# A change to a kernel

A Trainium2 kernel in Tile. Each change is traced through the code before it is run; then its result is given, and at the end why.

## The inputs

From the reference program:

~~~python
D_MODEL = 1024
BATCH = 1
SEQ = 1024
DEPTH = 1
N_HEADS_A = 4
HEAD_QK = 64
HEAD_V = 2 * HEAD_QK
ATTN_WIDTH = N_HEADS_A * HEAD_V
Q_BLOCK = 128
CONV_WIDTH = 512
CONV_KERNEL = 31
Q_COLS = N_HEADS_A * 2 * HEAD_QK
K_COLS = N_HEADS_A * 2 * HEAD_QK
V_COLS = ATTN_WIDTH
GLU_COLS = 2 * CONV_WIDTH
GATE_COLS = 2 * D_MODEL
IN_COLS = Q_COLS + K_COLS + V_COLS + GLU_COLS + GATE_COLS
D_FF = ((8 * D_MODEL + 3 * 256 - 1) // (3 * 256)) * 256
N_BUCKETS = 32
MAX_EXACT = 16
MAX_DISTANCE = 128
EPS = 1e-6
NEG_INF = -1e30
kernel_name = 'hybrid_diffattn_conformer_adaln_block'
_first_inputs = setup_inputs
_narrow_inputs = setup_inputs
~~~

The reference program's inputs, by name, type and shape:

~~~text
x: float32 [1, 1024, 1024]
c: float32 [1, 1024]
w_ada: float32 [1, 1024, 6144]
b_ada: float32 [1, 6144]
norm1_g: float32 [1, 1024]
norm2_g: float32 [1, 1024]
final_g: float32 [1024]
w_in: float32 [1, 1024, 4608]
lambda_q1: float32 [1, 64]
lambda_k1: float32 [1, 64]
lambda_q2: float32 [1, 64]
lambda_k2: float32 [1, 64]
rel_bias: float32 [32, 4]
attn_sub_g: float32 [1, 128]
w_o_attn: float32 [1, 512, 1024]
conv_w: float32 [1, 31, 512]
conv_b: float32 [1, 512]
conv_ln_g: float32 [1, 512]
conv_ln_b: float32 [1, 512]
w_o_conv: float32 [1, 512, 1024]
b_o_conv: float32 [1, 1024]
w_out: float32 [1, 1024, 1024]
w_ffn_in: float32 [1, 1024, 5632]
w_ffn_out: float32 [1, 2816, 1024]
~~~

## The kernel

This version passes the check below. Parts that the changes do not touch are left out, as marked.

~~~python
import math
from contextlib import ExitStack
from functools import partial
import concourse.bass as bass
import concourse.tile as tile
from concourse import mybir
from concourse.masks import make_identity
from concourse._compat import with_exitstack
F32 = mybir.dt.float32
F32R = mybir.dt.float32r
AF = mybir.ActivationFunctionType
ALU = mybir.AluOpType
# ... lines 13 to 15 left out
D = 1024
KD = D // P
KH = KD // 2
# ... lines 19 to 23 left out
NFF = DFF // P
# ... lines 25 to 27 left out
HB = 512
# ... lines 29 to 81 left out
O_CB = 72
O_LNG = 76
# ... lines 84 to 89 left out
def tile_hybrid_block(ctx: ExitStack, tc: tile.TileContext, xT, vecs, cvec, lamv, relb, bsel, bmask, jrev,
# ... lines 91 to 110 left out
    V, A, T, G = Engine(nc.vector), Engine(nc.scalar), Engine(nc.tensor), nc.gpsimd
# ... lines 112 to 115 left out
    wp = ctx.enter_context(tc.tile_pool(name="wp", bufs=2))
    tp = ctx.enter_context(tc.tile_pool(name="tp", bufs=4))
    sp = ctx.enter_context(tc.tile_pool(name="sp", bufs=NSLOT))
    dp = ctx.enter_context(tc.tile_pool(name="dp", bufs=1, space=bass.MemoryType.DRAM))
    def slot(name, dt=F32):
        return sp.tile([P, S], dt, tag="s4", name=name)
    def t2(name, dt=F32):
        return tp.tile([P, HB], dt, tag="t2", name=name)
# ... lines 124 to 128 left out
    def hf_sl(hf):
        return slice(hf * HB, (hf + 1) * HB)
    def split_hi(dst, src, scale=1.0):
        return A.activation(dst, src, AF.Copy, scale=scale)
    def split(hi, lo, src):
        split_hi(hi, src)
        V.tensor_tensor(out=lo, in0=src, in1=hi.bitcast(F32), op=ALU.subtract)
    def modulate(hi, lo, tmp, x, rstd, scale, shift):
        V.scalar_tensor_tensor(out=tmp, in0=x, scalar=scale, in1=rstd, op0=ALU.mult, op1=ALU.mult)
        A.activation(hi, tmp, AF.Identity, bias=shift)
        V.scalar_tensor_tensor(out=lo, in0=tmp, scalar=shift, in1=hi.bitcast(F32), op0=ALU.add, op1=ALU.subtract)
    class Weights:
        def __init__(self, src, n, name):
            self.src, self.n, self.name = src, n, name
        def load(self):
            self.raw = wp.tile([P, D], F32, tag="wraw", name=f"wr_{self.name}")
            if len(self.src.shape) == 3:
                k = self.src.shape[0]
                nc.sync.dma_start(self.raw[:, :self.n].rearrange("p (a n) -> p a n", a=k),
                                  self.src.rearrange("a p n -> p a n"))
            else:
                nc.sync.dma_start(self.raw[:, :self.n], self.src)
        def high(self):
            self.hi = wp.tile([P, D], F32R, tag="whi", name=f"wh_{self.name}")
            split_hi(self.hi[:, :self.n], self.raw[:, :self.n])
        def low(self):
            self.lo = wp.tile([P, D], F32R, tag="wlo", name=f"wl_{self.name}")
            V.tensor_tensor(out=self.lo[:, :self.n], in0=self.raw[:, :self.n], in1=self.hi.bitcast(F32)[:, :self.n],
                            op=ALU.subtract)
# ... lines 158 to 175 left out
    def sum_squares(st, m, src, n=KD, dve=False, one=False):
        sq = t2("sq")[:, 0:st.shape[-1]]
        if dve:
            last = V.tensor_tensor(out=sq, in0=src, in1=src, op=ALU.mult)
        else:
            last = A.activation(sq, src, AF.Square)
# ... lines 182 to 190 left out
    def rstd_from(pss, scale, after=None, new=None):
        if after is not None:
            table("natural_log", after)
        rs = []
        for ps in pss:
            r = (new or t2)("rstd")[:, 0:ps.shape[-1]]
            rs.append(r)
            lns = A.activation(r, ps, AF.Ln, bias=eps, scale=scale)
        with tc.issue_after(lns.ins):
            for r in rs:
                A.activation(r, r, AF.Exp, scale=-0.5)
        return rs
    def col(g, k):
        return cols[:, g * KD + k:g * KD + k + 1]
    def ada_sum(g, k, ch, run=lambda f, *a, **kw: f(*a, **kw)):
        i = g * KD + k
        run(V.tensor_tensor_reduce, out=ch, in0=ch, in1=crow, scale=1.0, scalar=bada[:, i:i + 1], op0=ALU.mult,
            op1=ALU.add, accum_out=col(g, k))
# ... lines 209 to 213 left out
    def ada_fetch(pool, tag, bufs=1):
# ... lines 215 to 229 left out
    def conv_steps(p, n):
        cv.append(u[p])
        cw = O_CW + p * CONV
        bias = vec[:, O_CB + p:O_CB + p + 1]
        def tap(s):
            return vec[:, cw + CONV - 1 - s:cw + CONV - s]
        for a in range(S - n, -1, -n):
            src = u[p]
# ... lines 238 to 270 left out
    bsum = small[:, 12:12 + KH]
# ... lines 272 to 279 left out
        V.tensor_scalar(out=bada[:, g * KD:(g + 1) * KD], in0=bada[:, g * KD:(g + 1) * KD], scalar1=1.0, scalar2=None,
                        op0=ALU.add)
# ... lines 282 to 293 left out
        return psG.tile([P, HB], F32, tag="G", name=name)
    with tc.tile_pool(name="psS", bufs=2, space=bass.MemoryType.PSUM) as psS, \
            tc.tile_pool(name="psT", bufs=2, space=bass.MemoryType.PSUM) as psT:
        def bankT(name):
            return psT.tile([P, HB], F32, tag="T", name=name)
        def rms_stat(get, dve=False):
# ... lines 300 to 318 left out
        def evac_q(ps, qk, hf):
            hs = hf_sl(hf)
            for j in range(2):
                q = qk[0][j]
                split_hi(q[rows(j), hs], ps[rows(j)], -0.125)
                V.scalar_tensor_tensor(out=q[rows(1 - j), hs], in0=ps[rows(j)], scalar=-0.125,
                                       in1=q.bitcast(F32)[rows(j), hs], op0=ALU.mult, op1=ALU.subtract)
        def evac_k(ps, qk, hf):
            hs = hf_sl(hf)
            for j in range(2):
# ... lines 329 to 331 left out
                V.tensor_tensor(out=qk[2][j][rows(j), hs], in0=ps[rows(j)], in1=kd.bitcast(F32)[rows(j), hs],
                                op=ALU.subtract)
# ... lines 334 to 336 left out
        with tc.tile_pool(name="st", bufs=2) as st:
            def xtile(k, hf):
                t = st.tile([P, HB], F32, tag="xs", name=f"xs{k}", bufs=NXB)
                nc.sync.dma_start(t, xT[k][:, hf_sl(hf)])
                return t
            def ada_load(k):
                adas.append([])
                for g in range(2):
                    ch = st.tile([P, D], F32, tag="ada", name="adac", bufs=NAD)
                    nc.sync.dma_start(ch, w_ada[g, k])
                    adas[k].append(ch)
            def wv_load(k):
                wr = st.tile([P, D], F32, tag="wvr", name="wvr", bufs=NWV)
                nc.sync.dma_start(wr.rearrange("p (a n) -> p a n", a=2), w_v[k:k + 2].rearrange("a p n -> p a n"))
                return wr
            def wv_hi(k):
                wh = slot(f"wvh{k}", F32R)
                act(split_hi, wh, wvr[k // 2])
                wvh.extend([wh[:, 0:HB], wh[:, HB:S]])
                wvs.append(wh)
            def wv_lo(k):
                wl = slot(f"wvl{k}", F32R)
                vec_(V.tensor_tensor, out=wl, in0=wvr[k // 2], in1=wvs[k // 2].bitcast(F32), op=ALU.subtract)
                wvl.extend([wl[:, 0:HB], wl[:, HB:S]])
            def wqk_load():
                for j in range(2):
                    raw = wp.tile([P, D], F32, tag="wraw", name="wqk")
                    nc.sync.dma_start(raw, w_in[j * H])
                    wqr.append(raw)
            def wqk_split(j):
                hi = wp.tile([P, D], F32R, tag="whi", name="wqkh")
                lo = wp.tile([P, D], F32R, tag="wlo", name="wqkl")
                act(split_hi, hi, wqr[j])
                vec_(V.tensor_tensor, out=lo, in0=wqr[j], in1=hi.bitcast(F32), op=ALU.subtract)
                wqk.append((hi, lo))
# ... lines 372 to 375 left out
            wvr.append(wv_load(0))
# ... lines 377 to 382 left out
            for j in range(2):
                pe(T.matmul, bcs[j], ones[0:1, :], crow[0:1, hf_sl(j)], start=True, stop=True)
# ... lines 385 to 388 left out
            for k in range(KD):
                sq = t2("sq")
                sqs.append(sq)
                act(A.activation, sq, xs[k], AF.Square)
                if k in KS:
                    j = KS.index(k)
                    act(A.activation, crow[:, hf_sl(j)], bcs[j], AF.Silu)
                if 0 < k < KD - 1:
                    vec_(V.tensor_tensor, out=sqs[0], in0=sqs[0], in1=sq, op=ALU.add)
# ... lines 398 to 404 left out
            act(A.activation, r0, ps, AF.Ln, bias=eps, scale=1.0 / D)
            act(A.activation, r0, r0, AF.Exp, scale=-0.5)
# ... lines 407 to 410 left out
            hs = hf_sl(0)
            def xn(k):
                if k < KD:
                    vec_(V.tensor_tensor, out=xs[k], in0=xs[k], in1=r0, op=ALU.mult)
            def lo0(k):
                vec_(V.tensor_tensor, out=hlo[k][:, hs], in0=xs[k], in1=hhi[k].bitcast(F32)[:, hs], op=ALU.subtract)
# ... lines 417 to 421 left out
            for k in range(KD):
                act(A.activation, xs[k], xs[k], AF.Identity, bias=col(0, k), scale=col(1, k))
# ... lines 424 to 426 left out
                if k % 2 == 0 and k + 2 < KD:
                    wvr.append(wv_load(k + 2))
# ... lines 429 to 445 left out
                vt = [(slice(t * P, (t + 1) * P), vps[t // 2][:, hf_sl(t % 2)]) for t in range(4)]
# ... lines 447 to 453 left out
                for i in range(QS[k - 1] if k else 0, QS[k]):
                    ks = slice(i * P, (i + 1) * P)
                    for j, w in enumerate(wqk):
                        mm3(gps[j], w[0][:, ks], w[1][:, ks], hhi[i][:, 0:HB], hlo[i][:, 0:HB], i == 0, i == KD - 1)
                for i in range(len(xs1), X1[k]):
                    xs1.append(xtile(i, 1))
            vf.extend(slot(f"vf{h}") for h in range(H))
            for t in range(4):
                evac_v(vps[t // 2][:, hf_sl(t % 2)], t)
# ... lines 463 to 468 left out
            for k in range(KD):
                ks = slice(k * P, (k + 1) * P)
                for j, w in enumerate(wqk):
                    mm3(gps[j], w[0][:, ks], w[1][:, ks], hhi[k][:, HB:S], hlo[k][:, HB:S], k == 0, k == KD - 1)
                for t in range(4, 8):
                    tcs = slice(t * P, (t + 1) * P)
                    mm3(vps[t // 2 - 2][:, hf_sl(t % 2)], hhi[k][:, tcs], hlo[k][:, tcs], wvh[k], wvl[k],
# ... lines 476 to 478 left out
            for t in range(4, 8):
                evac_v(vps[t // 2 - 2][:, hf_sl(t % 2)], t)
# ... lines 481 to 486 left out
        for j in range(2):
            V.tensor_tensor(out=lt[:, 2 * j, :], in0=lt[:, 2 * j, :], in1=lt[:, 2 * j + 1, :], op=ALU.mult)
            V.tensor_reduce(out=le[:, j:j + 1], in_=lt[:, 2 * j, :], axis=AX.X, op=ALU.add)
        A.activation(le, le, AF.Exp)
        V.tensor_tensor(out=nlam, in0=le[:, 0:1], in1=le[:, 1:2], op=ALU.subtract)
        V.tensor_scalar(out=nlam, in0=nlam, scalar1=LAM_INIT, scalar2=-1.0, op0=ALU.add, op1=ALU.mult)
        V.tensor_scalar(out=g08, in0=vec[:, O_SUBG:O_SUBG + 1], scalar1=(1.0 - LAM_INIT) * 2.0 ** -32, scalar2=None,
                        op0=ALU.mult)
# ... lines 495 to 502 left out
        V.tensor_tensor(out=bm[:H, 0:384], in0=bps[:H, 0:384], in1=bm[:H, 0:384], op=ALU.add)
# ... lines 504 to 516 left out
        class Proj:
            def __init__(self, col, begin, evac):
                self.begin, self.evac = begin, evac
                self.w = Weights(w_in[col], D, f"in{col}")
            def step(self, s):
# ... lines 522 to 527 left out
                mm3(self.ps, self.w.hi[:, ks], self.w.lo[:, ks], hhi[k][:, hf_sl(hf)], hlo[k][:, hf_sl(hf)],
# ... lines 529 to 531 left out
        def copy_half(ps, t, hf):
            A.activation(t[:, hf_sl(hf)], ps, AF.Copy)
# ... lines 534 to 540 left out
        def k_proj(h):
            def begin():
                qks[h].extend(k_tiles(h))
                return qks[h]
            return Proj(H + h, begin, evac_k)
        def lin_proj(p):
            def begin():
                u.append(slot(f"u{p}"))
# ... lines 549 to 555 left out
        def ga_proj(m):
            def begin():
                y.append(slot(f"y{m}"))
# ... lines 559 to 561 left out
        for h in range(H):
            work.extend([lin_proj(h), gate_proj(h)])
            work.extend([q_proj(h + 1), k_proj(h + 1)] if h < H - 1 else [ga_proj(m) for m in range(NGA)])
        pos = [0, 0]
        def project(n):
            for _ in range(n):
# ... lines 568 to 570 left out
                if i + 1 < len(work):
                    nxt = work[i + 1].w
                    if s_ == WL[0]:
                        nxt.load()
                    if s_ == WL[1]:
                        nxt.high()
                    if s_ == WL[2]:
                        nxt.low()
                work[i].step(s_)
                pos[:] = (i, s_ + 1) if s_ < 2 * KD - 1 else (i + 1, 0)
        class Softmax:
            def __init__(self, h, i, qk):
                self.h, self.i, self.qk, self.n = h, i, qk, (i + 1) * P
                st = tp.tile([P, 16], F32, tag="mn", name="mn", bufs=4)
                self.mn, self.ls = st[:, 0:4], st[:, 4:6]
# ... lines 586 to 588 left out
            def scores(self, j, ps):
                q, kd, kl = self.qk[0][j], self.qk[1][j], self.qk[2][j]
                qs = slice(self.i * P, (self.i + 1) * P)
                for c0 in range(0, self.n, HB):
                    cs = slice(c0, min(self.n, c0 + HB))
                    T.matmul(ps[:, cs], q[:, qs], kd[:, cs], start=True, stop=False)
                    T.matmul(ps[:, cs], q[:, qs], kl[:, cs], start=False, stop=True)
            def softmax(self, j, ps, e):
                mn, n, w0 = self.mn, self.n, self.w0
                init = mn[:, 2 + j:3 + j] if self.i >= 2 else 3.0e38
                V.tensor_tensor_reduce(out=ps[:, w0:n], in0=ps[:, w0:n], in1=self.bw, scale=1.0, scalar=init,
                                       op0=ALU.add, op1=ALU.min, accum_out=mn[:, j:j + 1])
                A.activation(e[:, :n], ps[:, :n], AF.Exp, bias=mn[:, j:j + 1], scale=-1.0,
                             accum_out=self.ls[:, j:j + 1])
            def run(self, j):
                mn, w0 = self.mn, self.w0
                if self.n > HB:
# ... lines 606 to 610 left out
                    self.es.append(e)
                elif j == 0:
                    pt = psS.tile([P, S], F32, tag="S", name="sc")
                    et = wt.tile([P, S], F32, tag="e", name="e", bufs=4)
                    pss = [pt[:, hf_sl(j)] for j in range(2)]
                    self.es = [et[:, hf_sl(j)] for j in range(2)]
# ... lines 617 to 623 left out
        def weights(es, ls, n):
            V.reciprocal(ls, ls)
            if n >= E2A:
                V.tensor_tensor(out=ls[:, 1:2], in0=ls[:, 1:2], in1=nlam, op=ALU.mult)
                A.activation(es[1][:, :n], es[1][:, :n], AF.Copy, scale=ls[:, 1:2])
            else:
                V.tensor_scalar(out=es[1][:, :n], in0=es[1][:, :n], scalar1=ls[:, 1:2], scalar2=nlam, op0=ALU.mult,
                                op1=ALU.mult)
            V.scalar_tensor_tensor(out=es[0][:, :n], in0=es[0][:, :n], scalar=ls[:, 0:1], in1=es[1][:, :n],
                                   op0=ALU.mult, op1=ALU.add)
            return es[0]
        def turn(jp, t, ws):
            last = t == jp
            wps = bankT("wps")
            for kb in (2 * t, 2 * t + 1):
                for qi in range(2):
# ... lines 640 to 642 left out
                    if last and kb == 2 * jp + 1:
                        c0 = 2 * P
                    T.transpose(wps[:, c0:c0 + P], ws[qi][:, kb * P:(kb + 1) * P], ident)
            n = 3 * P if last else 4 * P
            th, tl = (wt.tile([P, n], F32R, tag=f"wt{n}", name=nm, bufs=2 if last else 6) for nm in ("wth", "wtl"))
# ... lines 648 to 662 left out
        class Norm:
            sc = 2.0 ** (10 - 7 - 64)
            def __init__(self, h, hf):
                self.af = aT[h][:, hf_sl(hf)]
            def square(self):
                self.sq = t2("asq")
                A.activation(self.sq, self.af, AF.Square, scale=2.0 ** -5)
            def rsqrt(self):
# ... lines 671 to 673 left out
                A.activation(self.r, self.ps, AF.Ln, bias=eps64, scale=self.sc)
                A.activation(self.r, self.r, AF.Exp, scale=-0.5)
                self.last = A.activation(self.sq, self.r, AF.Square)
            def newton(self):
                V.scalar_tensor_tensor(out=self.sq, in0=self.ps, scalar=heps, in1=self.sq, op0=ALU.add, op1=ALU.mult)
                A.activation(self.sq, self.sq, AF.Copy, bias=1.5, scale=-0.5 * self.sc)
            def scale(self):
                V.tensor_tensor(out=self.r, in0=self.r, in1=self.sq, op=ALU.mult)
                V.scalar_tensor_tensor(out=self.r, in0=self.ps, scalar=SQ_MAX, in1=self.r, op0=ALU.is_lt, op1=ALU.mult)
                V.scalar_tensor_tensor(out=self.af, in0=self.af, scalar=g08, in1=self.r, op0=ALU.mult, op1=ALU.mult)
        conv_pool.append(wt)
# ... lines 685 to 687 left out
        for h in range(H):
            aT.append(slot(f"a{h}"))
            vh = slot(f"vh{h}", F32R)
            vl = slot(f"vl{h}", F32R)
# ... lines 692 to 702 left out
            def C_(n):
                if n and convs:
                    ntaps[0] += n
                    with tc.issue_after(V.last.ins):
# ... lines 707 to 714 left out
            def T_(jp, *ts):
                for t in ts:
                    tw.setdefault(jp, []).append(turn(jp, t, (wf[2 * jp], wf[2 * jp + 1])))
            def V_(jp):
                av_pair(h, jp, tw[jp], vh, vl)
            def W_(hf):
                split(vh[:, hf_sl(hf)], vl[:, hf_sl(hf)], vf[h][:, hf_sl(hf)])
            def Y_(hf, stage):
                if stage == 0:
                    nm[hf] = Norm(h, hf)
                (nm[hf].square, nm[hf].rsqrt, nm[hf].newton, nm[hf].scale)[stage]()
            def G_(stage):
                if stage == 0:
                    assert pos[0] > 4 * h + 1
                    with tc.issue_after(nm[0].last.ins):
# ... lines 730 to 732 left out
                else:
# ... lines 734 to 736 left out
                    G_.last = V.tensor_tensor(out=u[h], in0=u[h], in1=gts[h], op=ALU.mult)
                    if h < NCA:
                        convs.append(conv_steps(h, HB))
            steps = dict(F=F_, C=C_, S=S_, N=N_, T=T_, V=V_, W=W_, Y=Y_, G=G_)
            for x in PLAN[h].split():
                steps[x[0]](*[int(a) for a in x[1:].split(",")])
            gated = G_.last
# ... lines 744 to 746 left out
    with tc.tile_pool(name="ps2", bufs=6, space=bass.MemoryType.PSUM) as ps2, ExitStack() as fxs:
# ... lines 748 to 751 left out
        def bank(name):
            return ps2.tile([P, HB], F32, tag="B", name=name)
        conv_pool[0] = sx
        convs.extend(conv_steps(p, S) for p in range(NCA, NCV))
        class ConvNorm:
            def means(self):
# ... lines 758 to 760 left out
                for p in range(1, NCV):
                    V.tensor_tensor(out=acc, in0=cv[0] if p == 1 else acc, in1=cv[p], op=ALU.add)
                self.acc = acc
            def center(self):
                for hf in range(2):
                    ps = bankG("mu")
                    T.matmul(ps, ones, self.acc[:, hf_sl(hf)], start=True, stop=True)
                    mu = t2("mu")
                    A.activation(mu, ps, AF.Copy, scale=1.0 / (NCV * P))
                    for p in range(NCV):
                        cf = cv[p][:, hf_sl(hf)]
                        V.tensor_tensor(out=cf, in0=cf, in1=mu, op=ALU.subtract)
            def squares(self):
                self.sqs = []
                for hf in range(2):
                    for p in range(NCV):
                        sq = t2("csq")
                        self.last = A.activation(sq, cv[p][:, hf_sl(hf)], AF.Square)
                        if p:
                            V.tensor_tensor(out=self.sqs[hf], in0=self.sqs[hf], in1=sq, op=ALU.add)
                        else:
                            self.sqs.append(sq)
            def scales(self):
# ... lines 784 to 786 left out
                self.rs = rstd_from(pvs, 1.0 / (NCV * P), self.last)
            def finish(self):
                for p in range(NCV):
                    for hf in range(2):
                        cf = cv[p][:, hf_sl(hf)]
                        V.tensor_tensor(out=cf, in0=cf, in1=self.rs[hf], op=ALU.mult)
                for p in range(NCV):
                    ch, cl = slot(f"cvh{p}", F32R), slot(f"cvl{p}", F32R)
                    cacts.append((ch, cl))
                    A.activation(cv[p], cv[p], AF.Silu, bias=vec[:, O_LNB + p:O_LNB + p + 1],
                                 scale=vec[:, O_LNG + p:O_LNG + p + 1])
# ... lines 798 to 804 left out
        def ga(m, w, low):
            y.append(xslot(f"y{m}"))
            for hf in range(2):
                ps = (bankG if m == NGA else bank)("ga")
                gemm_half(ps, w, hacts, hf)
                A.activation(y[m][:, hf_sl(hf)], ps, AF.Sigmoid)
                advance(convs, CG[hf])
                if hf == 0:
                    low()
                    if m == NGA:
                        split_a(range(AS, H))
        def oa(m0, w, low):
            for i, m in enumerate((m0, m0 + 1)):
                for hf in range(2):
                    ps = bank("oa")
                    gemm_half(ps, [t[:, i * HB:(i + 1) * HB] for t in w], aacts, hf)
                    V.tensor_tensor(out=y[m][:, hf_sl(hf)], in0=ps, in1=y[m][:, hf_sl(hf)], op=ALU.mult)
                    advance(convs, CO[i])
                    if i == 0 and hf == 1:
                        low()
        def gc(m, w, low):
            sgcs.append(slot(f"sgc{m}"))
            for hf in range(2):
                f = stages.get((m, hf))
                if f == cn.finish:
                    low()
                    low = lambda: None
# ... lines 832 to 835 left out
                A.activation(sgcs[m][:, hf_sl(hf)], ps, AF.Sigmoid)
                advance(convs, CG[hf])
                if hf == 0:
                    low()
                ada_step(sx, AG[2 * m + hf], True)
        jobs = [(ga, m, Weights(w_in[GA + m], D, f"ga{m}")) for m in range(NGA, KD)]
        for m in range(0, KD, 2):
            i = [j[1] for j in jobs].index(m + 1) + 1
            jobs.insert(i + OAD if m + 2 < KD else len(jobs), (oa, m, Weights(w_oa[m:m + 2], D, f"oa{m}")))
        jobs.extend((gc, m, Weights(w_in[GA + KD + m], D, f"gc{m}")) for m in range(KD))
# ... lines 846 to 848 left out
        jobs[1][2].load()
        jobs[1][2].high()
        aacts = []
        def split_a(hs):
            for h in hs:
                aacts.append((slot(f"ah{h}", F32R), slot(f"al{h}", F32R)))
                split(*aacts[h], aT[h])
        split_a(range(AS))
        def run(jobs):
            for i, (job, m, w) in enumerate(jobs):
                nxt = jobs[i + 1] if i + 1 < len(jobs) else None
                if nxt and i:
                    nxt[2].load()
                    nxt[2].high()
                low = nxt[2].low if nxt else lambda: None
                if job == oc and m == 0:
                    in_order(OCH, (T, V))
                job(m, (w.hi, w.lo), low)
        yacts = []
        x1 = []
        h2acts = []
        def oc(m0, w, low):
            for i, m in enumerate((m0, m0 + 1)):
                yh = slot(f"yh{m}", F32R)
                yl = slot(f"yl{m}", F32R)
                yacts.append((yh, yl))
                for hf in range(2):
                    hs = hf_sl(hf)
                    sg = sgcs[m][:, hs]
                    ps = bank("oc")
                    gemm_half(ps, [t[:, i * HB:(i + 1) * HB] for t in w], cacts, hf)
                    V.scalar_tensor_tensor(out=sg, in0=ps, scalar=vec[:, O_BOC + m:O_BOC + m + 1],
                                           in1=sg, op0=ALU.add, op1=ALU.mult)
                    V.tensor_tensor(out=sg, in0=y[m][:, hs], in1=sg, op=ALU.add)
                    split(yh[:, hs], yl[:, hs], sg)
                    if i == 0 and hf == 1:
                        low()
                ada_step(sx, AO[m], OCH)
        class Norm2:
            def __init__(self, hf):
                self.hs = hf_sl(hf)
                self.one = hf == 0
            def add(self, m):
                self.sq = t2("sq")
                last = A.activation(self.sq, x1[m][:, self.hs], AF.Square)
                if m == 0:
                    self.acc = self.sq
                elif m < KD - 1 or self.one:
                    V.tensor_tensor(out=self.acc, in0=self.acc, in1=self.sq, op=ALU.add)
                if m == KD - 3:
                    self.last = last
            def stat(self):
                st = bankG("st2")
# ... lines 902 to 908 stand in the diff
            def shift(self, m):
                x = x1[m][:, self.hs]
                A.activation(x, x, AF.Identity, bias=col(3, m))
            def apply(self, m):
                self.scale(m)
                self.shift(m)
        norms = [Norm2(hf) for hf in range(2)]
        x1_d = dp.tile([KD, P, S], F32, name="x1_d")
        g_d = dp.tile([NFF, P, S], F32, name="g_d")
        gs_d = dp.tile([NST * 7, P, S], F32R, name="gs_d")
        acts = {}
        fx, ada_last = [], []
        def fslot(name, dt=F32):
            return fx[0].tile([P, S], dt, tag="raw", name=name, bufs=2)
        def act_block(name, j, src):
            t = slot(f"{name}_{j}", F32R)
            acts.setdefault(name, []).append(t)
            split(t[:, :HB], t[:, HB:], src)
        def apply0(m):
            norms[0].apply(m)
            act_block("A11" if m < KH else "A12", m % KH, x1[m][:, :HB])
        def wo(i, w, low):
            hf, m = divmod(i, KD)
            hs = hf_sl(hf)
            if i == 0:
                ada_step(None, len(ada_in), OCH)
                sxs.close()
                fx.append(fxs.enter_context(tc.tile_pool(name="fx", bufs=1)))
                for _ in range(2):
                    ada_fetch(fx[0], "raw", 2)
            if hf == 0:
                x1.append(slot(f"x1_{m}"))
                nc.sync.dma_start(x1[m], xT[m])
            low()
            ps = bank("wo")
            gemm_half(ps, w, yacts, hf)
            if i == KD + WS:
                norms[0].stat()
            V.scalar_tensor_tensor(out=x1[m][:, hs], in0=ps, scalar=col(2, m), in1=x1[m][:, hs],
                                   op0=ALU.mult, op1=ALU.add)
            G.dma_start(x1_d[m][:, hs], x1[m][:, hs])
            norms[hf].add(m)
            ada_step(fx[0], AW[hf][m], OCH)
# ... lines 952 to 957 stand in the diff
                for n in range(LEAD):
                    prepare(n)
        class Pair:
            PRODUCTS = (("A11", "B11", "X"), ("S1", "T1", "Z"), ("S2", "T2", "X"), ("S4", "B22", "Z"),
                        ("S3", "T3", "X"), ("A12", "B21", "Y"), ("A22", "T4", "X"))
            n = HB
            def __init__(self, i):
                self.i = i
                self.up = i % 2 == 1
                self.f = i // 2 * 2
                self.w, self.banks, self.kept = {}, {}, {}
            def shape(self, ap):
                return ap
            def raw(self, odd):
                if odd:
                    return fx[0].tile([P, D], F32, tag="raw", name="rawu", bufs=2)
                return wp.tile([P, D], F32, tag="wraw", name="rawg")
            def load(self):
                raw = []
                for n in range(2):
                    raw.append(self.raw(self.up))
                    nc.sync.dma_start(raw[n], w_fi[self.f + n + (NFF if self.up else 0)])
                (b11, b21), (b12, b22) = ((t[:, :HB], t[:, HB:]) for t in raw)
                self.b = dict(B11=b11, B21=b21, B12=b12, B22=b22)
            def source(self, name):
                b, n = self.b, self.n
                if name == "T1":
                    self.t = fx[0].tile([P, S], F32, tag="tt", name="tt", bufs=2)
                if name[0] == "T":
                    b[name] = self.shape(self.t[:, n:2 * n] if name == "T3" else self.t[:, :n])
                    x, y = dict(T1=("B12", "B11"), T2=("B22", "T1"), T3=("B22", "B12"), T4=("B21", "T2"))[name]
                    V.tensor_tensor(out=b[name], in0=b[x], in1=b[y], op=ALU.subtract)
                return b[name]
            def prepare(self, p):
                self.low(self.high(p))
            def high(self, p):
                name = self.PRODUCTS[p][1]
                src = self.b[name] if name in self.b else self.source(name)
# ... lines 996 to 1004 stand in the diff
                return acts[name]
            def product(self, p, part=None):
                an, bn, x = self.PRODUCTS[p]
                part = part or range(self.n // P)
                if part[0] == 0:
                    self.first = x not in self.banks
                first = self.first
                if first and part[0] == 0:
                    self.banks[x] = bank("f" + x.lower())
                w = self.w[bn]
                for k in part:
                    a = self.blocks(an)[k]
                    ks = slice(k * P, (k + 1) * P)
                    ls = slice(self.n + k * P, self.n + (k + 1) * P)
                    mm3(self.banks[x], w[:, ks], w[:, ls], a[:, :HB], a[:, HB:], first and k == 0,
                        k == self.n // P - 1, skip_group_check=not first)
            def keep(self, name, x):
                self.kept[name] = t2("kept" + name)
                A.activation(self.kept[name], self.banks[x], AF.Copy)
            def out(self, hf, n, x, kept=None):
                sg = hidden[self.f + n] = hidden.get(self.f + n) or slot(f"g{self.f + n}")
                sg, ps = sg[:, hf_sl(hf)], self.banks[x]
                if not self.up:
                    if kept:
                        V.tensor_tensor(out=sg, in0=ps, in1=self.kept[kept], op=ALU.add)
                    A.activation(sg, sg if kept else ps, AF.Silu)
                    return
                if kept:
                    t = self.kept[kept]
                    V.tensor_tensor(out=t, in0=ps, in1=t, op=ALU.add)
                    ps = t
                V.tensor_tensor(out=sg, in0=ps, in1=sg, op=ALU.mult)
            def evacuate(self, p):
                if p == 0:
                    self.keep("a", "X")
                elif p == 1:
                    self.keep("c", "Z")
                elif p == 2:
                    self.keep("b", "X")
                elif p == 3:
                    self.out(0, 1, "Z", "b")
                elif p == 4:
                    self.out(1, 1, "X", "c")
                    self.store(1)
                elif p == 5:
                    self.out(0, 0, "Y", "a")
                else:
                    self.out(1, 0, "X")
                    self.store(0)
            def store(self, n):
                f = self.f + n
                if self.up and f // 2 not in STR and f < NFF - 2:
                    G.dma_start(g_d[f], hidden[f])
        class Group(Pair):
# ... lines 1059 to 1065 left out
            def load(self):
                b = []
                for n in range(2):
                    raw = self.raw(self.up)
                    c0 = 2 * P * STR[0] + self.g * 2 * self.n
                    nc.sync.dma_start(raw[:, :2 * self.n], w_fo[self.m + n][:, c0:c0 + 2 * self.n])
                    t = raw[:, :2 * self.n].rearrange("p (a h n) -> p h a n", h=2, n=P)
                    b.append((t[:, 0], t[:, 1]))
                (b11, b21), (b12, b22) = b
                self.b = dict(B11=b11, B21=b21, B12=b12, B22=b22)
            def blocks(self, name):
                return gacts[self.g][name]
            def evacuate(self, p):
                hf, n, x = self.OUT[p]
                t = x1[self.m + n][:, hf_sl(hf)]
                V.scalar_tensor_tensor(out=t, in0=self.banks[x], scalar=col(5, self.m + n), in1=t, op0=ALU.mult,
                                       op1=ALU.add)
        def g_steps(i):
            a11, a21 = (hidden[2 * i][:, hf_sl(hf)] for hf in range(2))
            a12, a22 = (hidden[2 * i + 1][:, hf_sl(hf)] for hf in range(2))
            def step(name, src, x=None, y=None, op=ALU.subtract):
                def f():
                    t = src
                    if x is not None:
                        t = src if src is not None else t2("gs1")
                        V.tensor_tensor(out=t, in0=x, in1=y, op=op)
                    if name in ("A11", "S1", "S4"):
                        b = slot("gst", F32R)
                    else:
                        b = fx[0].tile([P, D], F32R, tag="wb", name="gstw", bufs=NWB - 4)
                    split_hi(b[:, :HB], t)
                    def rest():
                        V.tensor_tensor(out=b[:, HB:], in0=t, in1=b[:, :HB].bitcast(F32), op=ALU.subtract)
                        G.dma_start(gs_d[(i - STR[0]) * 7 + GB.index(name)], b)
                    return rest
                return f
            return [step("A12", a12), step("A22", a22), step("A11", a11), step("S1", None, a21, a22, ALU.add),
                    step("S3", a21, a11, a21), step("S2", a11, a22, a21), step("S4", a12, a12, a11)]
        hidden = {}
        pairs = [Pair(i) for i in range(NFF)]
        order = [(pairs[j], p) for p in (0, 5, 1, 2, 3, 4, 6) for j in range(2)]
        order += [(g, p) for g in pairs[2:] for p in range(7)]
        nblock, nfx = [0], [NWB - 4]
        def weight_block():
            n = nblock[0] % (nfx[0] + 4)
            nblock[0] += 1
            if n < nfx[0]:
                return fx[0].tile([P, D], F32R, tag="wb", name="wb", bufs=NWB - 4)
            return wp.tile([P, D], F32R, tag="whi" if n % 2 else "wlo", name="wbp")
# ... lines 1115 to 1124 stand in the diff
                    if 0 <= i - k < KH:
# ... lines 1126 to 1144 stand in the diff
            split_hi(t[:, :HB], src)
# ... lines 1146 to 1163 stand in the diff
        in_order(True, (T, V, A))
        for m in range(WA[KD], KD):
            apply0(m)
        two = pairs[:2]
        V.tensor_tensor(out=bsum, in0=cols[:, 3 * KD:3 * KD + KH], in1=cols[:, 3 * KD + KH:4 * KD], op=ALU.add)
        def products(p):
            for k in range(KH):
                for g in two:
                    g.product(p, (k,))
        def evacuations(p):
# ... lines 1174 to 1210 stand in the diff
        evacuations(6)
        prepare(16)
        nprep = 17
        gacts = {}
        x1 = []
        ORDER = [a for a, b, x in Pair.PRODUCTS]
        wanted = [(g, name, k) for g in range(NST // GP) for name in ORDER for k in range(GP)]
        def fetch_blocks(group, n):
            while n and wanted and wanted[0][0] == group:
                n -= 1
                g, name, k = wanted.pop(0)
                if GP * ORDER.index(name) + k in ((2, 3), (3, 4), (5, 6))[g]:
                    t = fx[0].tile([P, D], F32R, tag="wb", name="gbw", bufs=NWB - 4)
                else:
                    t = slot("gb", F32R)
                nc.gpsimd.dma_start(t, gs_d[(g * GP + k) * 7 + GB.index(name)])
                gacts.setdefault(g, {}).setdefault(name, []).append(t)
        def x1r():
            x1.append(slot(f"x1r{len(x1)}"))
            with tc.issue_after(T.last.ins):
                nc.sync.dma_start(x1[-1], x1_d[len(x1) - 1])
        seq = pairs + [Group(i) for i in range(NST // GP * KD // 2)]
        order += [(g, p) for g in seq[NFF:] for p in range(7)]
        late = []
        for n, (g, p) in enumerate(order):
            if n < 14:
                continue
            i = n // 7
            first = i < NFF
            if p == (1 if first else 3) and i + 2 < len(seq):
                seq[i + 2].load()
            g.product(p)
            if first and g.up and p == 4 and g.i // 2 in STR:
                late = g_steps(g.i // 2)
            lows = []
            for _ in range(2):
                if nprep < len(order) and nprep <= n + (LEAD if n < 16 else LEAD - 1 if nprep < 7 * NFF else LEAD2):
                    nfx[0] = NWB - 6 if nprep < 7 * NFF else 2
                    h = order[nprep][0]
                    lows.append(partial(h.low, h.high(order[nprep][1])))
                    nprep += 1
            if late:
                lows.append(late.pop(0)())
            g.evacuate(p)
            for f in lows:
                f()
            if first:
                if not g.up and p == 5 and ada_todo and g.i >= 4:
                    (c, k), ch = ada_todo.pop(0), slot("ada2")
                    nc.sync.dma_start(ch, w_ada[c, k])
                    ada_last.append((c, k, ch))
# ... lines 1262 to 1269 left out
            else:
                if p in (3, 5) and len(x1) < KD:
                    x1r()
                if i == NFF + 1 and p < 2:
                    with tc.issue_after(T.last.ins):
                        G.dma_start(g_d[NFF - 2 + p], hidden[NFF - 2 + p])
# ... lines 1276 to 1280 left out
        def fetch(f):
            raw = slot(f"gl{f}", F32R)
            nc.sync.dma_start(raw.bitcast(F32), g_d[f])
            return raw
        def g_split(f, raw):
            hi = slot(f"gh{f}", F32R)
# ... lines 1287 to 1293 left out
        for q in range(0, KD, S // (n * P)):
            nm = S // (n * P)
            lo = slot("fol", F32R)
            hi = slot("foh", F32R)
            raw = wp.tile([P, D], F32, tag="wraw", name="for")
# ... lines 1299 to 1302 left out
            for i in range(nm):
                wl.append((hi[:, i * n * P:(i + 1) * n * P], lo[:, i * n * P:(i + 1) * n * P]))
        parts = (slice(0, HB), slice(HB, HB + HB // 2), slice(HB + HB // 2, S))
# ... lines 1306 to 1310 left out
        def end(hs, engine):
            sums = rest if hs == parts[-1] else [accs[hs]]
            for i, t in enumerate(sums):
                T.matmul(stf[hs], ones, t, start=(i == 0 and not rest), stop=(i == len(sums) - 1))
            r = rstd_from([stf[hs]], 1.0 / D, lasts[hs], fslot if hs != parts[-1] else None)[0]
            for m in range(KD):
                t = x1[m][:, hs]
                if weighted(hs, m):
                    engine.tensor_tensor(out=t, in0=t, in1=r, op=ALU.mult)
                else:
                    V.scalar_tensor_tensor(out=t, in0=t, scalar=fg(m), in1=r, op0=ALU.mult, op1=ALU.mult)
                (nc.scalar if m % 2 and hs == parts[-1] else nc.sync).dma_start(outT[m][:, hs], t)
        for i, hs in enumerate(parts):
            nt = hs.stop - hs.start
            stf[hs] = bankG("stf")[:, 0:nt]
            one = hs != parts[-1]
            for m in range(KD):
                ps = bank("fo")[:, 0:nt]
                for k, (ah, al) in enumerate(g_acts):
                    ks = slice(k * P, (k + 1) * P)
                    mm3(ps, wl[m][0][:, ks], wl[m][1][:, ks], ah[:, hs], al[:, hs], k == 0, k == n - 1)
                    if not one and m == KD - 1 and k == 1:
                        T.matmul(stf[hs], ones, accs[hs], start=True, stop=False)
                if i and m == EP:
                    end(parts[i - 1], G)
                t = x1[m][:, hs]
                V.scalar_tensor_tensor(out=t, in0=ps, scalar=col(5, m), in1=t, op0=ALU.mult, op1=ALU.add)
                final = KD - 1 if one else KD - NL - 1
                sq = t2("sq")[:, 0:nt] if m else bank("acc")[:, 0:nt]
                if one or m < KD - 1:
                    sqi = A.activation(sq, t, AF.Square)
                else:
                    V.tensor_tensor(out=sq, in0=t, in1=t, op=ALU.mult)
                if m == 0:
                    accs[hs] = sq
                elif one or m < KD - NL:
                    acc = sq if m == final else accs[hs]
                    V.tensor_tensor(out=acc, in0=accs[hs], in1=sq, op=ALU.add)
                    accs[hs] = acc
                else:
                    rest.append(sq)
                if m == (KD - 3 if one else KD - 2):
                    lasts[hs] = sqi
                if weighted(hs, m):
                    A.activation(t, t, AF.Copy, scale=fg(m))
# ... lines 1356 to 1371 left out
def kernel(x, c, w_ada, b_ada, norm1_g, norm2_g, final_g, w_in, lambda_q1, lambda_k1, lambda_q2, lambda_k2,
# ... lines 1373 to 1393 left out
    wada = np.ascontiguousarray(np.transpose(w_ada[0])).reshape(6, KD, P, D)
    wv = np.ascontiguousarray(w_in[0][:, 1024:1536]).reshape(KD, P, HB)
# ... lines 1396 to 1404 left out
    for n, a in named:
        arrays[f"in_{n}"] = a
        args.append(nc.dram_tensor(f"in_{n}", a.shape, mybir.dt.from_np(a.dtype), kind="ExternalInput").ap())
# ... lines 1408 to 1412 left out
    return np.ascontiguousarray(np.transpose(oT.reshape(D, S))).reshape(1, S, D)
~~~

## The check

Each version is built for the chip and then run in the instruction-level simulator with its race detector on. The run must end, and the outputs must be finite and agree with the reference within bounds. A version can fail by a data race, a semaphore race, a deadlock, NaN or inf, wrong values, a read of memory that it has not written, or a refusal by the build. The simulator fills memory that was never written with NaN and refuses most reads of bytes that still belong to an earlier tile. Tile gives a tile its slot at its first write; tiles of one tag take their slots in the order in which the code first writes them, while other ready work may be reordered; a deadlock over slots is found when the kernel is built.

## Change 1, to the kernel above

~~~diff
--- before.py
+++ after.py
@@ -902,7 +902,7 @@
                 T.matmul(st, ones, self.acc, start=True, stop=self.one)
                 if not self.one:
                     T.matmul(st, ones, self.sq, start=False, stop=True)
-                self.r = rstd_from([st], 1.0 / D, self.last)[0]
+                self.r = rstd_from([st], 1.0 / D, self.last, None if self.one else slot)[0]
             def scale(self, m):
                 x = x1[m][:, self.hs]
                 V.scalar_tensor_tensor(out=x, in0=x, scalar=col(4, m), in1=self.r, op0=ALU.mult, op1=ALU.mult)
@@ -952,6 +952,9 @@
             if hf:
                 for j in range(WA[m], WA[m + 1]):
                     apply0(j)
+            if i == 2 * KD - 1:
+                for j in range(KH - 2):
+                    weigh22(j)
             if i == 2 * KD - 2:
                 pairs[0].load()
                 pairs[1].load()
@@ -996,9 +999,13 @@
                 w = self.w[name] = weight_block()
                 split_hi(self.shape(w[:, :self.n]), src)
                 return w, src
-            def low(self, part):
+            def low(self, part, dma=False):
                 w, src = part
                 n = self.n
+                if dma:
+                    A.activation(w[:, n:2 * n], w[:, :n].bitcast(F32), AF.Copy, scale=-1.0)
+                    G.dma_start(w[:, n:2 * n], src, accum_op=ALU.add)
+                    return
                 V.tensor_tensor(out=self.shape(w[:, n:2 * n]), in0=src, in1=self.shape(w[:, :n].bitcast(F32)),
                                 op=ALU.subtract)
             def blocks(self, name):
@@ -1115,10 +1122,10 @@
         def prepare(n):
             if n < len(order):
                 order[n][0].prepare(order[n][1])
-        def both(*ns):
+        def both(*ns, dma=False):
             parts = [(order[n][0], order[n][0].high(order[n][1])) for n in ns]
             for g, part in parts:
-                g.low(part)
+                g.low(part, dma)
         def staged(*stages):
             for i in range(KH + len(stages) - 1):
                 for k, f in enumerate(stages):
@@ -1126,19 +1133,46 @@
                         f(i - k)
         def new_block(name):
             acts[name] = [None] * KH
-        sums1 = {}
+        wide, sums1, a22s = [], [], []
+        def weigh22(j):
+            a22s.append(x1[KH + j][:, HB:])
+            A.activation(a22s[j], a22s[j], AF.Copy, scale=col(4, KH + j))
+        def weigh1(j):
+            if j % 2 == 0:
+                wide.append(slot(f"s1_{j}"))
+            sums1.append(wide[-1][:, hf_sl(j % 2)])
+            V.scalar_tensor_tensor(out=sums1[j], in0=x1[j][:, HB:], scalar=col(4, j), in1=a22s[j], op0=ALU.mult,
+                                   op1=ALU.add)
         def scale1(j):
-            for m in (j, KH + j):
-                norms[1].scale(m)
+            if j >= KH - 2:
+                weigh1(j)
+            t = sums1[j]
+            V.tensor_tensor(out=t, in0=t, in1=norms[1].r, op=ALU.mult)
             acts["S1"][j] = slot(f"S1_{j}", F32R)
-            t = sums1[j] = two[j % 2].t[:, HB:]
-            V.tensor_tensor(out=t, in0=x1[j][:, HB:], in1=x1[KH + j][:, HB:], op=ALU.add)
             A.activation(acts["S1"][j][:, :HB], t, AF.Identity, bias=bsum[:, j:j + 1])
-            for m in (j, KH + j):
-                norms[1].shift(m)
         def low1(j):
             t = acts["S1"][j]
             V.scalar_tensor_tensor(out=t[:, HB:], in0=sums1[j], scalar=bsum[:, j:j + 1],
+                                   in1=t[:, :HB].bitcast(F32), op0=ALU.add, op1=ALU.subtract)
+        def sum2(j):
+            t = sums1[j]
+            V.scalar_tensor_tensor(out=t, in0=t, scalar=bsum[:, j:j + 1], in1=x1[j][:, :HB], op0=ALU.add,
+                                   op1=ALU.subtract)
+            high("S2", j, t)
+        def sum3(j):
+            norms[1].scale(j)
+            a21 = x1[j][:, HB:]
+            V.scalar_tensor_tensor(out=a21, in0=x1[j][:, :HB], scalar=col(3, j), in1=a21, op0=ALU.subtract,
+                                   op1=ALU.subtract)
+            high("S3", j, a21)
+        def sum22(j):
+            t = a22s[j]
+            V.tensor_tensor(out=t, in0=t, in1=norms[1].r, op=ALU.mult)
+            acts["A22"][j] = slot(f"A22_{j}", F32R)
+            A.activation(acts["A22"][j][:, :HB], t, AF.Identity, bias=col(3, KH + j))
+        def low22(j):
+            t = acts["A22"][j]
+            V.scalar_tensor_tensor(out=t[:, HB:], in0=a22s[j], scalar=col(3, KH + j),
                                    in1=t[:, :HB].bitcast(F32), op0=ALU.add, op1=ALU.subtract)
         def high(name, j, src):
             t = acts[name][j] = slot(f"{name}_{j}", F32R)
@@ -1146,18 +1180,10 @@
         def low(name, j, src):
             t = acts[name][j]
             V.tensor_tensor(out=t[:, HB:], in0=src, in1=t[:, :HB].bitcast(F32), op=ALU.subtract)
-        def sums(j):
-            a11, a21, a22 = x1[j][:, :HB], x1[j][:, HB:], x1[KH + j][:, HB:]
-            V.tensor_tensor(out=a21, in0=a11, in1=a21, op=ALU.subtract)
-            V.tensor_tensor(out=a11, in0=a22, in1=a21, op=ALU.subtract)
-            high("S2", j, a11)
         def sum4(j):
             a12 = x1[KH + j][:, :HB]
-            V.tensor_tensor(out=a12, in0=a12, in1=x1[j][:, :HB], op=ALU.subtract)
+            V.tensor_tensor(out=a12, in0=a12, in1=sums1[j], op=ALU.subtract)
             high("S4", j, a12)
-        def blocks(name, get):
-            new_block(name)
-            staged(lambda j: high(name, j, get(j)), lambda j: low(name, j, get(j)))
         jobs += [(oc, m, Weights(w_oc[m:m + 2], D, f"oc{m}")) for m in range(0, KD, 2)]
         jobs.extend((wo, i, Weights(w_out[i % KD], D, f"wo{i}")) for i in range(2 * KD))
         run(jobs)
@@ -1174,37 +1200,44 @@
             for g in two:
                 g.evacuate(p)
         both(6, 7, 8, 9)
+        for j in range(KH - 2):
+            weigh1(j)
+        for t in ("T3", "T4"):
+            for g in two:
+                g.source(t)
+        pairs[2].load()
+        pairs[3].load()
         two[0].product(0)
         norms[1].stat()
+        for j in range(KH - 2, KH):
+            weigh22(j)
         two[1].product(0)
-        evacuations(0)
         new_block("S1")
         for g in two:
             g.product(5)
         staged(scale1, low1)
+        both(10, 11, dma=True)
+        evacuations(0)
         products(1)
         new_block("S2")
-        staged(sums, lambda j: low("S2", j, x1[j][:, :HB]))
+        staged(sum2, lambda j: low("S2", j, sums1[j]))
         evacuations(5)
         evacuations(1)
         products(2)
         new_block("S4")
         staged(sum4, lambda j: low("S4", j, x1[KH + j][:, :HB]))
+        both(12, 13, dma=True)
         evacuations(2)
         products(3)
-        for t in ("T3", "T4"):
-            for g in two:
-                g.source(t)
-        pairs[2].load()
-        pairs[3].load()
-        both(10, 11)
-        blocks("S3", lambda j: x1[j][:, HB:])
+        new_block("S3")
+        staged(sum3, lambda j: low("S3", j, x1[j][:, HB:]))
         evacuations(3)
         for g in two:
             g.product(4)
-        both(12, 13)
-        blocks("A22", lambda j: x1[KH + j][:, HB:])
-        evacuations(4)
+        two[0].evacuate(4)
+        new_block("A22")
+        staged(sum22, low22)
+        two[1].evacuate(4)
         for g in two:
             g.product(6)
         both(14, 15)
~~~

### Trace

1. The diff in order, with KD = 8, KH = 4, HB = 512.
- `Norm2.stat`: for hf = 1, r comes from `slot` (tag s4) instead of t2.
- `wo`: at i = 15, `weigh22(0)` and `weigh22(1)` scale x1[4] and x1[5], second halves, in place.
- `low(part, dma)`: ScalarE writes -hi into w[:, n:2n], then a GpSimd DMA adds src there.
- `both` passes `dma` on.
- `wide`, `sums1`, `a22s` and new functions for S1, S2, S3, A22. `scale1` and `sum4` change, `sums` and `blocks` go.
- The schedule: T3/T4 and the loads of pairs 2 and 3 come earlier, both(10,11) and both(12,13) earlier and by DMA, evacuations(0) later, pair 0's evacuate(4) before A22.

2. The algebra, j = 0. Write a21 = x·col4·r + col3, likewise a22. `weigh22` makes x1[4] = x·col4; `weigh1` makes x1[0]·col4(0) + a22s[0]; `scale1` multiplies by r and adds bsum = col3(0) + col3(4). That is a21 + a22 = S1. `sum2` adds bsum to the scaled sum and subtracts x1[0][:, :HB] = a11, giving a21 + a22 - a11. The removed code gave a22 - (a11 - a21), the same value. `sum4` subtracts sums1[j], which now holds S2, as the removed line subtracted a11 after it had become S2. `sum3`: (a11 - col3) - x·col4·r = a11 - a21. `sum22`: a22s·r, with col3 added in both the high and the low part. All values match.

3. Is any input overwritten before its last read? x1[j][:, HB:] is first changed by `norms[1].scale(j)` in `sum3`, and `weigh1(j)` reads it earlier. a22s[j] is read by `weigh1(j)` before `sum22` multiplies it. x1[j][:, :HB] is no longer overwritten, so `sum3` still finds a11. sums1[j] is changed by `sum2` only after all of staged(scale1, low1). Closed.

4. Does `weigh22` at i = 15 destroy something? For j = 0, 1 it touches x1[4], x1[5], written at i = 12, 13; their squares and the `x1_d` stores were issued there. Tile orders the in-place write after those reads. x1[6] and x1[7] are scaled later, after `stat`. The final residual reloads from x1_d, which holds unscaled values. Is col(4, 4) ready? `ada_step(fx[0], AW[hf][m], OCH)` stands before the new lines, and right after the run `apply0(m)` reads col(4, m) up to m = 7 with no printed ada step between. Any left-out lines that run between the two can only add steps later than `weigh22`; none is visible. The names are defined before `run(jobs)`, so the late binding works.

5. Lists: weigh1(0), weigh1(1) fill wide[0] halves; scale1(2) calls weigh1(2), which opens wide[1]; scale1(3) fills its second half. weigh22(2), (3) run before that. Indices 0 to 3 of sums1 and a22s are appended in order.

6. T tiles: self.t has T1, T2, T4 in [:, :n] and T3 in [:, n:]. T2's high and low for both pairs are order 6, 7, finished in the code before the new source loop. T4 = B21 - T2 then overwrites T2, legal in place. T3 takes the half formerly borrowed for sums1, which no longer uses it. b contains T3 and T4, so `high` does not recompute them.

7. Loads of pairs 2 and 3 reuse wraw and raw. Who still reads the old raws? Order 0 to 9 uses B11, B21, T1, T2, B22; T3 and T4 are the remaining readers and precede the loads in the code. The DMA lows read self.t, not raw. The tt slots are next written by pair 2's T1 at order 15, after both(12,13); Tile makes that wait for the DMA's read. Closed.

8. Weight blocks: both(6,7,8,9) precedes every product. If 0 to 5 are the LEAD blocks, ten are live at once, so the ring holds at least ten. Blocks 10 and 11 then reuse at earliest 0 and 1, whose product 0 is earlier on T; 12 and 13 at earliest reuse 2 and 3, whose product 5 is earlier. No wait points forward.

9. The DMA low: dst w[:, n:2n] F32R in SBUF, src F32 in SBUF. The Trainium skill's DMA page puts accumulation and casts on GpSimd only and says a float32r destination always casts; G is nc.gpsimd, so both features have the right issuer. ScalarE first writes -hi, so the sum is src - hi. The same page warns that an accumulate reads its destination and writes later, with nothing holding the bytes; the only other accesses are the -hi write before and the matmuls after, which Tile orders with semaphores on the same tile. High and low halves do not overlap, and each element is named once. Whether a builder check objects to an accumulate into F32R is not stated; this remains a residual doubt.

10. PSUM: X, Y, Z for two pairs are six banks, and ps2 has six. Is evacuations(0) still between p0 and p2 on X? It stands before products(1), and p2 is later. Pair 1's evacuate(4) stands before product(6) reopens X by accumulation. Kept tiles: a×2 until evacuations(5), c×2, b×2 until evacuations(3): four t2 slots at most. Here the long-lived r would have competed, and it has been moved to s4. The acc and sq tiles end at `stat`.

11. s4 slots. NSLOT is left out, so the peak is counted. At S4: x1 8, A11, A12, S1, S2, S4 20, hidden[0] 1, r 1 = 30; wide has its last read in sum4(3), before S4_3 is written. In S3 and then A22: before A22_0, 24 blocks + x1[4..7] 4 + hidden 2 + r 1 = 31; A22_0 makes 32, and A22_1 would make 33 unless low22(0) frees x1[4] first. The old A22 peak was 32. Is 33 available? Later the steady state holds 28 blocks, two hidden tiles, further hidden tiles still being stored, gst and ada2 tiles, likely as many. The limit itself is in omitted code, so this closes by plausibility only.

12. In-order queues T, V, A: `stat` on T stands after two[0].product(0) and needs only squares already issued. V: weigh1(0, 1), sources, then weigh1(2) after weigh22(2) on A; A's weigh22 follows the Ln and Exp, which need the `stat` matmuls. products(1) needs S1, whose producers need r alone; both(10,11) needs blocks freed by product 0. Evacuations(0) needs product 0. These waits point backwards, so they form no cycle.

13. Legality: every new scalar_tensor_tensor has SBUF operands with [P,1] scalars; `sum22` and `weigh22` are ordinary forms. r is slot("rstd")[:, 0:512], matching the 512-wide operands.

14. Weighing. No fault is met. The riskiest new access is the accumulating DMA into w[:, n:2n]; it is closed by the -hi activation before it on the same tile and the GpSimd issuer. Second is the one extra s4 slot near A22. Forecast: the version should pass.

Verdict before the run: it passes the check (chance of passing: 77 in 100).

### Result

The version passed the check. It also gave the right result on a Trainium2 chip.

## Why change 1 passed

A near version deadlocked:

~~~text
DeadlockException: Deadlock detected!
Tile rawg_5953 (needed by I-5954, InstDMACopy from kernel.py::982) is waiting for a slot of tag 'wraw' of pool 'wp' (bufs=2); all of that tag's slots are held by rawg_5598, rawg_5600.
Tile rawu_6088 (needed by I-6089, InstDMACopy from kernel.py::982) is waiting for a slot of tag 'raw' of pool 'fx' (bufs=2); all of that tag's slots are held by rawu_5602, rawu_5604.
Tile keptb_5796 (needed by I-5797, InstActivation from kernel.py::101) is waiting for a slot of tag 't2' of pool 'tp' (bufs=4); all of that tag's slots are held by keptb_5794, keptc_5742, keptc_5744, rstd_5623.
[cut]
~~~

From that version to this one:

~~~diff
--- before.py
+++ after.py
@@ -903,5 +903,5 @@
                 if not self.one:
                     T.matmul(st, ones, self.sq, start=False, stop=True)
-                self.r = rstd_from([st], 1.0 / D, self.last)[0]
+                self.r = rstd_from([st], 1.0 / D, self.last, None if self.one else slot)[0]
             def scale(self, m):
                 x = x1[m][:, self.hs]
@@ -954,5 +954,5 @@
                     apply0(j)
             if i == 2 * KD - 1:
-                for j in range(KH - 1):
+                for j in range(KH - 2):
                     weigh22(j)
             if i == 2 * KD - 2:
@@ -1136,15 +1136,14 @@
         wide, sums1, a22s = [], [], []
         def weigh22(j):
-            if not wide:
-                wide.extend(slot(f"su{i}") for i in range(KH))
-                for i in range(KH):
-                    sums1.append(wide[i // 2][:, hf_sl(i % 2)])
-                    a22s.append(wide[KH // 2 + i // 2][:, hf_sl(i % 2)])
-            A.activation(a22s[j], x1[KH + j][:, HB:], AF.Copy, scale=col(4, KH + j))
+            a22s.append(x1[KH + j][:, HB:])
+            A.activation(a22s[j], a22s[j], AF.Copy, scale=col(4, KH + j))
         def weigh1(j):
+            if j % 2 == 0:
+                wide.append(slot(f"s1_{j}"))
+            sums1.append(wide[-1][:, hf_sl(j % 2)])
             V.scalar_tensor_tensor(out=sums1[j], in0=x1[j][:, HB:], scalar=col(4, j), in1=a22s[j], op0=ALU.mult,
                                    op1=ALU.add)
         def scale1(j):
-            if j == KH - 1:
+            if j >= KH - 2:
                 weigh1(j)
             t = sums1[j]
@@ -1202,5 +1201,5 @@
                 g.evacuate(p)
         both(6, 7, 8, 9)
-        for j in range(KH - 1):
+        for j in range(KH - 2):
             weigh1(j)
         for t in ("T3", "T4"):
@@ -1211,11 +1210,12 @@
         two[0].product(0)
         norms[1].stat()
-        weigh22(KH - 1)
+        for j in range(KH - 2, KH):
+            weigh22(j)
         two[1].product(0)
-        both(10, 11, dma=True)
         new_block("S1")
         for g in two:
             g.product(5)
         staged(scale1, low1)
+        both(10, 11, dma=True)
         evacuations(0)
         products(1)
~~~

The easiest place to break was the `t2` tag (`tp`, `bufs=4`). The change lets the second norm's r live longer. The code before the change used r for the last time in `scale1`; now `sum3` and `sum22` read it too, and `sum22` comes after `evacuations(2)` and `evacuations(3)`.

`evacuations(1)` keeps two `keptc`, read only by evacuate(4). `evacuations(2)` keeps two `keptb`, read by evacuate(3). That is four tiles, so r would be the fifth.

The near version took r by `rstd_from([st], 1.0 / D, self.last)[0]`, hence from `t2`. Its message lists that state: `keptb_5796` waits while `keptb_5794`, `keptc_5742`, `keptc_5744` and `rstd_5623` hold all four slots. With T, V and A in order, the reads that would release any of them stand later than this `keep`. The `wraw` and `raw` waits are likely downstream.

`None if self.one else slot` puts r in tag `s4`, so the four kept tiles fit. The rule, a tile holds its slot until its last access, follows from the message and the code's `bufs=4`. NSLOT is not printed; the pass shows `s4` suffices.

The trace in hindsight. The forecast was right. Step 10 decided it: at most four kept tiles in `t2`, with r "moved to s4". Recounted, two `keptc` plus two `keptb` make four, and r would make five.

Step 12 is false in "whose producers need r alone": S1 also needs `sums1`, made by `weigh1` from `weigh22`'s output, and `bsum`. No cycle follows, as those stand earlier.

Guesses: step 4 on what left-out lines "can only add", step 8 on LEAD and the block ring, step 11 on NSLOT. Step 11's sums (30 at S4, 31 before A22_0) recount.

The pass settles the build's view of the F32R accumulating DMA, the `s4` space and col(4, 4); the chip run also gave the right result.

To carry over. When a change moves later the last read of a tile from a small rotating tag, count that tile together with the other tiles of the tag that are live at the same time before that read; if the largest such sum exceeds `bufs` and the in-order queues put every release behind the write that waits for the slot, the build deadlocks.
